# A change to a kernel

A Trainium2 kernel in Tile. Each change is traced through the code before it is run; then its result is given, and at the end why.

## The inputs

From the reference program:

~~~python
D_MODEL = 1024
BATCH = 1
SEQ = 1024
DEPTH = 2
CTX_LEN = 256
GRID_W = 64
MIX_W = D_MODEL
FOURIER_W = MIX_W // 4
FOURIER_GROUPS = 4
FOURIER_GD = FOURIER_W // FOURIER_GROUPS
POOL_W = MIX_W // 4
POOL_WINDOWS = (2, 4, 8, 16)
POOL_GD = POOL_W // len(POOL_WINDOWS)
ATTN_W = MIX_W - FOURIER_W - POOL_W
QK_DIM = 64
V_DIM = 2 * QK_DIM
N_HEADS = ATTN_W // V_DIM
QK_W = N_HEADS * 2 * QK_DIM
Q_BLOCK = 128
ROPE_THETA = 10000.0
EPS = 1e-6
A_OFF = 0
B_OFF = A_OFF + FOURIER_W
Q_OFF = B_OFF + POOL_W
K_OFF = Q_OFF + QK_W
V_OFF = K_OFF + QK_W
G_OFF = V_OFF + ATTN_W
IN_W = G_OFF + MIX_W
DEPTH_2 = 1
CHUNK = 64
SUB = 16
N_SUB = CHUNK // SUB
A_HEADS = 8
A_DK = 128
A_KEY = A_HEADS * A_DK
A_DV = D_MODEL // A_HEADS
B_HEADS = 4
B_KEY = D_MODEL // 2
B_DK = B_KEY // B_HEADS
B_DV = D_MODEL // B_HEADS
B_RANK = 16
B_GATE_NORM = 16.0
C_HEADS = 8
C_DK = 128
C_KEY = C_HEADS * C_DK
C_DV = D_MODEL // C_HEADS
C_CONV = 4
C_QKV = 2 * C_KEY + D_MODEL
D_FF = 4 * D_MODEL
def setup_inputs(seed=0):
    out = dict(first_inputs(seed))
    for name, value in second_inputs(seed + 1).items():
        if name != "x":
            out[name + "_2"] = value
    return out
def setup_inputs(seed=0):
    import zlib
    import numpy as np
    out = dict(_drawn_inputs(seed))
    spreads = {}
    factors = {'qk_norm_g': 8.0, 'lam_vecs': 2.81, 'subln_g': 3.789}
    for name, (base, spread) in spreads.items():
        noise = np.random.default_rng([zlib.crc32(name.encode()), seed]).standard_normal(out[name].shape)
        drawn = base * np.exp(spread * noise) if base else spread * noise
        out[name] = jnp.asarray(drawn.astype(out[name].dtype))
    for name, factor in factors.items():
        out[name] = (out[name] * factor).astype(out[name].dtype)
    return out
~~~

## The kernel

This version passes the check below. Parts that the changes do not touch are left out, as marked.

~~~python
import math
from contextlib import ExitStack, nullcontext
import numpy as np
import concourse.bass as bass
import concourse.tile as tile
from concourse import mybir
F32 = mybir.dt.float32
F32R = mybir.dt.float32r
I32 = mybir.dt.int32
AF = mybir.ActivationFunctionType
ALU = mybir.AluOpType
AX = mybir.AxisListType
ADD, SUB, MUL, MAX, MIN = ALU.add, ALU.subtract, ALU.mult, ALU.max, ALU.min
D = 1024
KT = 8
TX = 1024
TC = 256
T = TX + TC
NTT = T // 128
SEG = ((0, 512), (512, 512), (1024, 256))
# ... lines 21 to 32 stand in the diff
def shape_tables():
    t = {}
    t["ident"] = np.eye(128, dtype=np.float32)
    rows = TX // 64
    row = np.repeat(np.arange(rows), 64).astype(np.float32)
    col = np.tile(np.arange(64), rows).astype(np.float32)
    inv = (np.float32(10000.0) ** (-np.arange(0, 32, 2, dtype=np.float32) / np.float32(32))).astype(np.float32)
    ar, ac = row[:, None] * inv[None], col[:, None] * inv[None]
    ang = np.concatenate([ar, ar, ac, ac], axis=-1).astype(np.float64)
    cos, sin = np.cos(ang).T, np.sin(ang).T
    sign = np.where(np.arange(64) % 32 < 16, -1.0, 1.0)[:, None]
    rope = np.stack([np.tile(cos, (2, 1)), np.tile(sin * sign, (2, 1))], 1)
    t["rope"] = np.ascontiguousarray(rope.astype(np.float32))
    for n, L in (("dft_x", TX), ("dft_c", TC)):
        i = np.arange(L // 2)
        a = 2 * np.pi * ((i[:, None] * i[None]) % L) / L
        t[n] = (np.stack([np.cos(a), np.sin(a)]) / np.sqrt(L)).astype(np.float32)
    i = np.arange(64)
    a = 2 * np.pi * ((i[:, None] * i[None]) % 64) / 64
    z = np.zeros((2, 128, 128))
    for g in range(2):
        z[0, g * 64:g * 64 + 64, g * 64:g * 64 + 64] = np.cos(a) / 8
        z[1, g * 64:g * 64 + 64, g * 64:g * 64 + 64] = -np.sin(a) / 8
    t["dft_ch"] = z.astype(np.float32)
    inv_w = np.zeros((128, 2))
    edge = np.ones((128, 2, 16))
    for tl in range(2):
        for g in range(2):
            w = (2, 4, 8, 16)[tl * 2 + g]
            lo, hi = w // 2, w - w // 2 - 1
            p = slice(g * 64, g * 64 + 64)
            inv_w[p, tl] = 1.0 / w
            for j in range(lo):
                edge[p, tl, j] = w / (j + hi + 1)
            for j in range(16 - hi, 16):
                edge[p, tl, j] = w / (16 - j + lo)
    t["pool_t"] = np.concatenate([inv_w, edge.reshape(128, 32)], 1).astype(np.float32)
    j, i = np.arange(128)[:, None], np.arange(128)[None]
    t["tri"] = np.stack([j <= i, j + 0 * i >= 0], 1).astype(np.float32)
    t["dmin"] = np.where(i >= j, 0.0, -1e30).astype(np.float32)
    i, j = np.arange(32)[:, None], np.arange(32)[None]
    lv = [i == j] + [(i // m == j // m + 1) & (j // m % 2 == 0) for m in (1, 2, 4, 8, 16)]
    t["lvmask"] = np.tile(np.stack([m.T for m in lv], 1), (4, 1, 1)).astype(np.float32)
    ind = np.zeros((128, 14))
    ind[:, 10] = ind[:, 13] = 1
    ind[:64, 0] = 1 / 64
    ind[64:, 1] = 1 / 64
    ind[:, 2:4] = 1
    ind[:, 4] = -0.5
    for n, L in enumerate((TX, TC)):
        ind[:, 6 + 2 * n] = 1 / np.sqrt(L)
        ind[:, 7 + 2 * n] = -1 / np.sqrt(L)
    t["ind"] = ind.astype(np.float32)
    return t
ORDER = "E0 O S1 T0 H0 M1 XP XT PA XH XO T1 DV S0 W E1 H1 PB M0 k T2 H2 R Q L2 PC k XR k"
LAG = 3
SOON, EARLY = 600, 2
AHEAD, NAHEAD = 100, 2
LATE = dict(w4=("yt", "ym", "mix", "xn"), w2=("sssq", "ssacc", "ntt", "xts"))
SMALL = ("nms", "nrs", "ntmp")
FIRST = 4
AFT = 5
CTX = 1, 5
NA, N2 = 1, 3
class Tiles:
    def __init__(self, tiles):
        self.tiles = tiles
    def __getitem__(self, i):
        t = self.tiles[i[1]]
        return t[i[0], i[2]] if len(i) > 2 else t
class Model:
    def __init__(self, tc, a, out, ctx, dbg=None, stop=None):
        self.tc, self.nc, self.a, self.out, self.ctx = tc, tc.nc, a, out, ctx
        self.dbg = dbg or (lambda *x: None)
        self.stop = stop
        self.turns = {}
        self.late = []
    def grid(self, name, shape, *counts):
        if not counts:
            return self.dr.tile(shape, F32, name=name)
# ... lines 113 to 162 left out
        mm(ps, a[0], b[0], start=first, stop=False)
        mm(ps, a[0], b[1], start=False, stop=False)
        mm(ps, a[1], b[0], start=False, stop=last)
# ... lines 166 to 176 left out
    def proceed(self, stages=None):
# ... lines 178 to 182 left out
        if stages:
            self.late.append(stages)
# ... lines 185 to 330 left out
    def load_x(self, x, g, ss, sp, tp):
        nc, a = self.nc, self.a
        off, ln = SEG[g]
        for t in range(ln // 128):
# ... lines 335 to 347 left out
            nc.scalar.activation(out=sq, in_=st, func=AF.Square, accum_out=ss[:, i:i + 1])
# ... lines 349 to 353 left out
        V = nc.vector
# ... lines 355 to 386 left out
        V.tensor_tensor(out=m, in0=pt, in1=b.unsqueeze(2).to_broadcast([128, 4, 2]), op=ADD)
# ... lines 388 to 395 left out
    def rms_bcast(self, xk, ln):
        nc, sp = self.nc, self.np_
        acc = sp.tile([128, 512], F32, tag="ssacc", name="ssacc", bufs=1)[:, :ln]
        for k in range(8):
            if k == 0:
                nc.scalar.activation(out=acc, in_=xk[0], func=AF.Square)
                continue
            sq = sp.tile([128, 512], F32, tag="sssq", name="sssq", bufs=2)[:, :ln]
            nc.scalar.activation(out=sq, in_=xk[k], func=AF.Square)
            nc.vector.tensor_tensor(out=acc, in0=acc, in1=sq, op=ADD)
        nt = ln // 128
        ps = self.npp.tile([128, 4, 2], F32, tag="st", name="st", bufs=1)
# ... lines 408 to 419 left out
        self.nc.tensor.matmul(ps, col.to_broadcast([128, 128]), self.ident, start=True, stop=True)
    def norm_mod(self, l, xk, g, rs=None):
# ... lines 422 to 426 left out
        for k in range(8):
# ... lines 428 to 430 left out
            if rs is not None and k % 2:
                nc.scalar.activation(out=tt, in_=tt, func=AF.Identity, bias=shift)
                acts.append(nc.scalar.activation(out=h[0][:, k], in_=tt, func=AF.Copy))
# ... lines 434 to 447 left out
    def layer(self, l):
# ... lines 449 to 461 left out
        def more(n=1):
            for _ in range(n):
                while open_:
                    next(open_.pop(), 0)
                if left:
                    with self.tc.issue_after(self.mark.ins):
                        open_.append(self.mod_stages(*left.pop(0), mw, tp, 5, True, "fo", 5))
                        next(open_[0])
        with ExitStack() as es:
# ... lines 471 to 522 left out
            for t in range(NTT):
                v.append(vp.tile([128, 512], F32, tag=f"v_f{t}", name="v_f"))
# ... lines 525 to 562 left out
    def load_y(self, yp, y_d, g, ks, n=8, m=3, sp=None):
# ... lines 564 to 566 left out
        for k in ks:
# ... lines 568 to 573 left out
            hi.append(yh)
            lo.append(yl)
        return hi, lo
    def qk_evac(self, l, kind, head, g, ps, qk_d, rope, sp, late, tp):
        nc = self.nc
        V = nc.vector
# ... lines 580 to 587 left out
        nc.scalar.activation(out=sq, in_=ps, func=AF.Square)
# ... lines 589 to 601 left out
        V.tensor_scalar(out=ms, in0=stp[:, :nt].rearrange("p t m -> p m t"), scalar1=EPS, scalar2=None, op0=ADD)
# ... lines 603 to 617 left out
        V.tensor_tensor(out=w, in0=st, in1=bc, op=MUL)
# ... lines 619 to 632 left out
    def attention(self, l, es, ak, ps_s, qk_d, v, g_d, y_d, upd):
        nc = self.nc
        V, G, mm = nc.vector, nc.gpsimd, nc.tensor.matmul
# ... lines 636 to 641 left out
        def prep(hd):
# ... lines 643 to 645 left out
            for m in range(2):
# ... lines 647 to 649 left out
                todo.append((t[:, 0:2], qk_d[hd][m][0:2].rearrange("i u d t -> (u d) i t")))
                todo.append((t[:, 2, :TQ], qk_d[hd][m][2, :, :, :TQ].rearrange("u d t -> (u d) t")))
# ... lines 652 to 700 left out
        def turn_h(t, i):
            if t and i < len(t.grp):
                n = t.grp[i]
                if t.qt % 2 == 0:
                    t.parts.append(self.ring(sp, [128, n, 256], F32, f"p_f{n}", 4 if n == 4 else 2))
# ... lines 706 to 721 left out
        for hd in range(4):
            for qt in range(8):
                steps.append(tile_of(hd, qt, steps[-1].parts if qt % 2 else []))
# ... lines 725 to 742 left out
        def step(i):
# ... lines 744 to 753 left out
            def ocopy():
                if done:
# ... lines 756 to 760 left out
                    if done.qt in (3, 7):
                        ends.append([i, key, done.qt])
# ... lines 763 to 768 left out
            def turn_hx():
                t = cx[2]
                if t:
                    if t.qt == 8:
                        t.parts.append(sp.tile([128, 2, 256], F32, tag="p_x", name="p_x", bufs=1))
# ... lines 774 to 780 left out
            def ocopy_x():
                if cp:
# ... lines 783 to 785 left out
                    ends.append([i + 6 - CTX[1], key, 9])
# ... lines 787 to 809 left out
            def square():
                for e, j, a in each():
                    if j == 0:
                        e.append(self.norm_square(*a, g_d))
# ... lines 814 to 830 left out
    def norm_square(self, hd, t0, n, oT, sp, g_d):
# ... lines 832 to 836 left out
        nc.scalar.activation(out=sq[:, :ln], in_=oT[:, :ln], func=AF.Square)
# ... lines 838 to 843 left out
        V = self.nc.vector
# ... lines 845 to 849 left out
        V.scalar_tensor_tensor(out=ms, in0=ps[:, 2, 0:2 * n:2], scalar=1.0 / 128, in1=tmp, op0=MUL, op1=ADD)
# ... lines 851 to 864 left out
        V, G = nc.vector, nc.gpsimd
# ... lines 866 to 984 left out
    def home(self, tag):
        if tag == "y":
            return self.hp
        return self.mp if tag in {RING.get(n, home) for home, names in LATE.items() for n in names} else self.mq
    def wt(self, name, shape=None, dt=F32):
        tag = RING.get(name, "w4")
        return self.home(tag).tile(shape or [128, TX], dt, tag=tag, name=name, bufs=BUFS[tag])
    def wh(self, name, shape=None, dt=F32):
        tag = RING.get(name, "w2")
# ... lines 994 to 996 left out
    def mixer(self, es):
# ... lines 998 to 1017 left out
        end = 1 + max(i for i, n in enumerate(MIX_LAST.split()) if n not in LAST)
        for p, order in zip(range(4), (MIX, MIX, MIX, MIX_LAST)):
# ... lines 1020 to 1068 left out
    def m_n(self, p):
# ... lines 1070 to 1075 left out
        sm = self.wt("sm")[0:32]
# ... lines 1077 to 1084 left out
        z, e = ([self.wt(n) for _ in range(4)] for n in ("bz", "be"))
# ... lines 1086 to 1105 left out
    def gates(self, p, g0, br, f):
# ... lines 1107 to 1111 left out
        for tt in range(4):
# ... lines 1113 to 1118 left out
            sg = self.wh("gs", [128, 2, 256])
# ... lines 1120 to 1131 left out
    def out_norm(self, o, p, f0, br, eps, dv):
        nc = self.nc
        V = nc.vector
# ... lines 1135 to 1137 left out
        if new:
            for i in range(n):
                h["y"][f0 + i] = self.wt(f"y{f0 + i}", [128, 8, 128])
        for cs in (slice(0, 4), slice(4, 8)) if p == 3 and br == 2 else (slice(0, 8),):
            nt = cs.stop - cs.start
            gt = []
            for i in range(n):
                t = self.wt("gt", [128, 8, 128])[:, cs] if nt == 8 else self.wh("gth", [128, 4, 128])
                nc.sync.dma_start(out=t, in_=self.g2_d[br][2 * p + f0 + i][:, cs])
                gt.append(t)
            ss = [self.st("on_ss", [128, 8])[:, :nt] for _ in o]
            ms, rs, tmp = (self.st(f"on_{k}", [128, 8])[:, :nt] for k in ("ms", "rs", "tmp"))
            for i, ot in enumerate(o):
                for c in range(nt):
                    junk = self.st("on_j", [128, 128], bufs=2)
                    nc.scalar.activation(out=junk, in_=ot[:, cs.start + c], func=AF.Square, accum_out=ss[i][:, c:c + 1])
# ... lines 1154 to 1169 left out
    def m_Y(self, p, f):
# ... lines 1171 to 1173 left out
        for g in range(2):
# ... lines 1175 to 1179 left out
            else:
                t = self.wt("yt", [128, 2, 512], F32R)
# ... lines 1182 to 1190 left out
    def m_Aq(self, p):
        nc = self.nc
        q = self.heads[p]["aq"] = [self.wt("aq") for _ in range(2)]
# ... lines 1194 to 1204 left out
    def m_Af(self, p):
        nc = self.nc
        f_, k = self.heads[p]["af"], self.heads[p]["ak"] = [[self.wt(n) for _ in range(2)] for n in ("af", "ak")]
# ... lines 1208 to 1215 left out
    def m_Av(self, p):
# ... lines 1217 to 1220 left out
        v = self.heads[p]["av"] = [self.wt("v0", [128, 8, 128]) for _ in range(2)]
# ... lines 1222 to 1227 left out
    def m_Bk(self, p):
        qk = self.heads[p]["bqk"] = [self.wt("bq"), self.wt("bk")]
# ... lines 1230 to 1234 left out
    def m_GB(self, p):
        h = self.heads[p]
        z = self.wt("bz")
# ... lines 1238 to 1240 left out
    def values(self, cols, v=None, segs=(0, 1)):
        v = v or [self.wt("v", [128, 8, 128]) for _ in range(2)]
# ... lines 1243 to 1247 left out
    def gla(self, q_, P_, k_, v, o):
        nc = self.nc
        V, G, mm = nc.vector, nc.gpsimd, nc.tensor.matmul
        ndv = len(v)
        o += [self.wt("o", [128, 8, 128]) for _ in range(ndv)]
# ... lines 1253 to 1344 left out
        V = nc.vector
        ps = self.tpp.tile([128, 8, 32], F32, tag="tp", name="dsp")
# ... lines 1347 to 1352 left out
        V.tensor_tensor(out=x, in0=ps[:, :, 16:24], in1=ab[:, 1].unsqueeze(1).to_broadcast([128, 8, 8]), op=ADD)
# ... lines 1354 to 1356 left out
        V.scalar_tensor_tensor(out=x, in0=x, scalar=0.0, in1=e, op0=MAX, op1=ADD)
        ea = mp.tile([128, 8], F32, name="ds_ea")
        nc.scalar.activation(out=ea, in_=ab[:, 0], func=AF.Exp)
        V.scalar_tensor_tensor(out=x, in0=x, scalar=-1.0, in1=ea.unsqueeze(1).to_broadcast([128, 8, 8]), op0=MUL, op1=MUL)
# ... lines 1361 to 1364 left out
        V.tensor_copy(out=bb, in_=ps2)
        self.bcum = bb[:, 0].rearrange("p (a b) -> p a b", b=8)
        kd = mp.tile([128, 64], F32, name="ds_kd")
        V.tensor_tensor(out=kd, in0=bb[:, 1], in1=bb[:, 0], op=SUB)
# ... lines 1369 to 1377 left out
        V.tensor_copy(out=two[:, 0], in_=self.bcum.rearrange("p c h -> p h c"))
        V.tensor_scalar(out=two[:, 1], in0=self.eb.rearrange("p c h -> p h c"), scalar1=-1.0, scalar2=None, op0=MUL)
# ... lines 1380 to 1382 left out
        V.tensor_copy(out=rows, in_=tp)
        self.dec_d = self.dr.tile([2, 8, TX], F32, name="dec_d")
        nc.sync.dma_start(out=self.dec_d.rearrange("j h (c t) -> (j h c) t", t=128), in_=rows)
    def conv(self, p, part):
        nc, V = self.nc, self.nc.vector
        out = [self.wt("cvo") for _ in range(2)]
# ... lines 1389 to 1407 left out
    def sumsq_tokens(self, t, nm):
        nc = self.nc
        ps = self.tpp.tile([128, 8, 2], F32, tag="tp", name=nm)
        for g in range(2):
            sq = self.wh("sqt")
            nc.scalar.activation(out=sq, in_=t[:, 512 * g:512 * g + 512], func=AF.Square)
# ... lines 1414 to 1428 left out
    def m_CP(self, p, f):
        nc = self.nc
        V, G, mm = nc.vector, nc.gpsimd, nc.tensor.matmul
# ... lines 1432 to 1434 left out
        d = self.wt("D", [128, 8, 128])
# ... lines 1436 to 1441 left out
        kd = self.wt("kd", [128, 8, 128])
# ... lines 1443 to 1449 left out
        for c in range(8):
            junk = self.st("on_j", [128, 128], bufs=2)
            nc.scalar.activation(out=junk, in_=kd[:, c], func=AF.Square, accum_out=ms[:, c:c + 1])
        V.tensor_scalar(out=ms, in0=ms, scalar1=EPS, scalar2=None, op0=ADD)
        bR, nk = (h[n][f] for n in ("bR", "nk"))
        V.reciprocal(out=bR, in_=ms)
        V.tensor_tensor(out=bR, in0=bR, in1=self.beta[:, :, hd], op=MUL)
        G.tensor_tensor(out=kd, in0=kd, in1=self.kds[:, :, hd:hd + 1].to_broadcast([128, 8, 128]), op=MUL)
        m_ = self.wt("Mt", [128, 8, 128])
# ... lines 1459 to 1470 left out
        V.tensor_tensor(out=nk, in0=ms, in1=rs, op=MUL)
        h["Mt"][f], h["D"][f], h["KD"][f] = m_, d, kd
    def m_I(self, p):
        nc = self.nc
        V, G = nc.vector, nc.gpsimd
        md, ud = self.heads[p]["md"], self.heads[p]["ud"]
        mr = self.wt("mr", [128, 32, 32])
# ... lines 1478 to 1493 left out
    def m_U(self, p, f):
        nc = self.nc
        V, G, mm = nc.vector, nc.gpsimd, nc.tensor.matmul
        h = self.heads[p]
        ud, Mt = h["ud"], h["Mt"][f]
        u = self.wt("U", [128, 8, 128])
# ... lines 1500 to 1521 left out
        V.tensor_scalar(out=t[32:64, :, 0:32], in0=tp[32:64], scalar1=-1.0, scalar2=None, op0=MUL)
        for b in (0, 2):
            V.tensor_scalar(out=u[32 * b:32 * b + 32, :, 32 * b + 32:32 * b + 64], in0=up[32 * b:32 * b + 32], scalar1=-1.0, scalar2=None, op0=MUL)
        yp = self.lvp.tile([128, 8, 64], F32, tag="lv", name="yp64")
        for c in range(8):
            mm(yp[64:128, c], Mt[0:64, c, 64:128], t[0:64, c], start=True, stop=True, tile_position=(0, 64))
        V.tensor_copy(out=yb[64:128], in_=yp[64:128])
        up = self.lvp.tile([128, 8, 64], F32, tag="lv", name="up64")
        for c in range(8):
            mm(up[0:64, c], yb[64:128, c], u[64:128, c, 64:128], start=True, stop=True, tile_position=(64, 0))
        V.tensor_scalar(out=u[0:64, :, 64:128], in0=up[0:64], scalar1=-1.0, scalar2=None, op0=MUL)
        h["U"][f] = u
    def m_CQ(self, p, f):
        nc = self.nc
        V, mm = nc.vector, nc.tensor.matmul
        h = self.heads[p]
        kT, vT, qT, D = (h[n] for n in ("kT", "vT", "qT", "D"))
        hd = 2 * p + f
        v = h["cv"][f] = self.wt("cvt", [128, 8, 128])
        for g in range(2):
            tp = self.tpp.tile([128, 4, 128], F32, tag="tp", name="vtp")
            for j in range(4):
                c = 4 * g + j
                nc.tensor.transpose(tp[:, j], vT[f][:, c * 128:(c + 1) * 128], self.ident)
            cs = slice(4 * g, 4 * g + 4)
            V.tensor_tensor(out=v[:, cs], in0=tp, in1=h["nk"][f][:, cs].unsqueeze(2).to_broadcast([128, 4, 128]), op=MUL)
        ps = self.sumsq_tokens(qT[f], "qss")
        ep = self.st("c_eps", [128, 8], bufs=4)
        V.tensor_scalar(out=ep, in0=ps[:, :, 0], scalar1=EPS, scalar2=EPS * 128, op0=ADD, op1=MUL)
        h["eps"][f] = ep
        PT = D[f]
        qd = h["qd"][f] = self.wt("qd")
        nc.sync.dma_start(out=qd, in_=self.dec_d[1, hd].partition_broadcast(128))
        for g in range(2):
            cs = slice(4 * g, 4 * g + 4)
            qk = self.lvp.tile([128, 4, 128], F32, tag="lv", name="qk")
            for j in range(4):
                c = 4 * g + j
                s = slice(c * 128, c * 128 + 128)
                mm(qk[:, j], kT[f][:, s], qT[f][:, s], start=True, stop=True)
            V.tensor_tensor(out=PT[:, cs], in0=qk, in1=D[f][:, cs], op=MUL)
            s = slice(512 * g, 512 * g + 512)
            nc.gpsimd.tensor_tensor(out=qd[:, s], in0=qT[f][:, s], in1=qd[:, s], op=MUL)
    def m_D(self, p, f):
        nc = self.nc
        V, mm = nc.vector, nc.tensor.matmul
        h = self.heads[p]
        hd = 2 * p + f
        kT, KD, U, PT, qd, v = (h[n][f] for n in ("kT", "KD", "U", "D", "qd", "cv"))
        o = h["oC"][f] = self.wt("co", [128, 8, 128])
        st = None
        for c in range(8):
            cs = slice(c * 128, c * 128 + 128)
            if c % 4 == 0:
                ops = self.op_.tile([128, 4, 128], F32, tag="o", name="cops")
            if c:
                rp = self.spp.tile([128, 128], F32, tag="s", name="rp")
                mm(rp, kT[:, cs], st, start=True, stop=True)
                r = self.st("c_r", [128, 128], bufs=3)
                V.scalar_tensor_tensor(out=r, in0=rp, scalar=self.eb[:, c, hd:hd + 1], in1=v[:, c], op0=MUL, op1=ADD)
            else:
                r = v[:, c]
            xp = self.spp.tile([128, 128], F32, tag="s", name="xp")
            mm(xp, U[:, c], r, start=True, stop=True)
            vn = self.st("c_vn", [128, 128], bufs=3)
            V.tensor_scalar(out=vn, in0=xp, scalar1=h["bR"][f][:, c:c + 1], scalar2=None, op0=MUL)
            dst = ops[:, c % 4]
            if c:
                mm(dst, qd[:, cs], st, start=True, stop=False)
            mm(dst, PT[:, c], vn, start=c == 0, stop=True)
            if c % 4 == 3:
                nc.scalar.activation(out=o[:, c - 3:c + 1], in_=ops, func=AF.Copy)
            if c < 7:
                sp = self.spp.tile([128, 128], F32, tag="s", name="csp")
                mm(sp, KD[:, c], vn, start=True, stop=True)
                new = self.st("c_st", [128, 128], bufs=3)
                if c == 0:
                    V.tensor_scalar(out=new, in0=sp, scalar1=-1.0, scalar2=None, op0=MUL)
                else:
                    V.scalar_tensor_tensor(out=new, in0=st, scalar=self.al[:, c, hd:hd + 1], in1=sp, op0=MUL, op1=SUB)
                st = new
            if c % 4 == 3:
# ... lines 1604 to 1617 stand in the diff
        y = [Tiles(o["y"][j] + [self.heads[3]["yt"][f, g][j] for f in range(2)]) for j in range(2)]
        for wb in range(4):
            t = self.wt("mix", [128, 2, 512])
            o["mix"] += [t[:, 0], t[:, 1]]
            def evac(f, g, ps):
                self.nc.vector.tensor_copy(out=t[:, f], in_=ps)
            self.proj_fm([self.a["w_out_2"][0][:, 256 * wb:256 * wb + 256]], {g: y}, (g,), evac)
            yield
    def o_N(self, g):
        nc, V = self.nc, self.nc.vector
        off, ln = SEG[g]
        mix = self.mo[g]["mix"]
        bp = self.rms_bcast(mix, ln)
        x2 = self.mo[g]["x2"] = []
        for k in range(8):
            if k % 2 == 0:
                t = self.wt("xn", [128, 2, 512])
                nc.scalar.dma_start(out=t, in_=self.x_d[2][:, k:k + 2, off:off + ln])
            x = t[:, k % 2]
            V.scalar_tensor_tensor(out=mix[k], in0=mix[k], scalar=self.vec["ln_mix_post_2"][:, k:k + 1], in1=bp, op0=MUL, op1=MUL)
            nc.gpsimd.tensor_tensor(out=x, in0=x, in1=mix[k], op=ADD)
            self.dbg(f"xm_{k}_{g}", x)
            x2.append(x)
        self.new_h(g)
        self.norm_gain(x2, self.vec["ln_mlp_pre_2"], g)
    def o_X(self, g):
        nc = self.nc
        off, x2 = SEG[g][0], self.mo[g]["x2"]
        for t in range(4):
            for q in range(2):
                ps = self.tpp.tile([128, 4, 128], F32, tag="tp", name="xtp")
                for j in range(4):
                    nc.tensor.transpose(ps[:, j], x2[4 * q + j][:, t * 128:(t + 1) * 128], self.ident)
                st = self.wh("xts")
                nc.scalar.activation(out=st, in_=ps.rearrange("p a b -> p (a b)"), func=AF.Copy)
                nc.scalar.dma_start(out=self.x2_t[off // 128 + t][:, 512 * q:512 * q + 512], in_=st)
    def mlp(self):
        nc, a = self.nc, self.a
        V = nc.vector
        with ExitStack() as es:
            self.pp = self.pool("pp", bufs=4, space=PSUM, ctx=es)
            gp = self.pool("hid", ctx=es)
            ap = self.pool("dnp", space=PSUM, ctx=es)
            fp = self.fp
            for th in range(2):
                for fh in range(2):
                    hid = []
                    for wb in range(8):
# ... lines 1666 to 1672 stand in the diff
                            V.tensor_tensor(out=hl, in0=r, in1=hh.bitcast(F32), op=SUB)
                            hid.append((hh, hl))
                        c0 = 2048 * fh + 256 * wb
                        with self.tc.high_priority(offset=AHEAD) if th + fh == 0 and wb < NAHEAD else nullcontext():
                            self.proj_fm([a["w_up_2"][0][:, c0:c0 + 256]], self.h, (th,), evac_u)
                    if fh == 0:
                        acc = [gp.tile([128, D], F32, tag=f"acc{t}", name=f"acc{t}", bufs=1) for t in range(4)]
                        ss = gp.tile([128, 4, 2], F32, tag="ss", name="ss", bufs=2)
                    if th + fh == 0:
                        lnp = gp.tile([128, D], F32, name="lnp")
                        nc.scalar.dma_start(out=lnp, in_=a["ln_mlp_post_2"][0].partition_broadcast(128))
                    for ob in range(2):
                        os_ = slice(512 * ob, 512 * ob + 512)
                        ps = [ap.tile([128, 512], F32, tag=f"dn{t}", name=f"dn{t}", bufs=1) for t in range(4)]
                        for kk in range(16):
                            r0 = 2048 * fh + 128 * kk
                            w = self.split_wide(a["w_down_2"][0][r0:r0 + 128, os_])
                            for t in range(4):
                                ts = slice(128 * t, 128 * t + 128)
                                self.mm3(ps[t], (hid[kk][0][:, ts], hid[kk][1][:, ts]), w, kk == 0, kk == 15)
                        for t in range(4):
                            d = acc[t][:, os_]
                            if fh == 0:
                                V.tensor_copy(out=d, in_=ps[t])
                                continue
                            V.tensor_tensor(out=d, in0=d, in1=ps[t], op=ADD)
                            sq = gp.tile([128, 512], F32, tag="fsq", name="fsq", bufs=2)
                            nc.scalar.activation(out=sq, in_=d, func=AF.Square, accum_out=ss[:, t, ob:ob + 1])
                            nc.gpsimd.tensor_tensor(out=d, in0=d, in1=lnp[:, os_], op=MUL)
                ms, rs, tmp = (gp.tile([128, 4], F32, tag=f"f{n}", name=f"f{n}", bufs=2) for n in ("ms", "rs", "tmp"))
                V.tensor_reduce(out=ms, in_=ss, axis=AX.X, op=ADD)
                V.tensor_scalar(out=ms, in0=ms, scalar1=1.0 / D, scalar2=EPS, op0=MUL, op1=ADD)
                self.rsqrt(rs, ms, tmp)
                for t in range(4):
                    row = 512 * th + 128 * t
                    xt = (self.wt("y0") if t % 2 else gp.tile([128, D], F32, tag="fx", name="fx", bufs=2))
                    nc.sync.dma_start(out=xt, in_=self.x2_t[row // 128])
                    V.scalar_tensor_tensor(out=xt, in0=acc[t], scalar=rs[:, t:t + 1], in1=xt, op0=MUL, op1=ADD)
                    nc.sync.dma_start(out=self.out[0, row:row + 128], in_=xt)
        self.h_es.close()
_INS = [
    "x", "c", "ctx", "c_ctx", "norm_g", "w_mod", "b_mod", "w_in", "w_fourier", "w_pool", "pool_scale", "qk_norm_g",
    "lam_vecs", "subln_g", "w_out", "ln_mix_pre_2", "ln_mix_post_2", "ln_mlp_pre_2", "ln_mlp_post_2", "w_in_2",
    "hgrn_lb_logits_2", "gla_w_gk_2", "gla_b_gk_2", "gdn_conv_2", "gdn_a_log_2", "gdn_dt_bias_2",
    "hgrn_onorm_2", "gla_onorm_2", "gdn_onorm_2", "w_out_2", "w_up_2", "w_down_2",
]
_OUTS = [((1, 1024, 1024), "float32")]
def kernel(**inputs):
    import concourse.bacc as _bacc
    from concourse.bass_utils import run_bass_kernel_spmd as _run
    nc = _bacc.Bacc("TRN2", target_bir_lowering=False, num_devices=1)
    arrays, args = {}, {}
    given = {name: inputs[name] for name in _INS}
    given.update(shape_tables())
    for name, value in given.items():
        v = np.ascontiguousarray(value)
        arrays[f"in_{name}_dram"] = v
        args[name] = nc.dram_tensor(f"in_{name}_dram", v.shape, mybir.dt.from_np(v.dtype), kind="ExternalInput").ap()
    shape, dtype = _OUTS[0]
    out = nc.dram_tensor("out_0_dram", shape, mybir.dt.from_np(np.dtype(dtype)), kind="ExternalOutput").ap()
    with tile.TileContext(nc, schedule_with_timeline_sim=True) as tc, ExitStack() as ctx:
        Model(tc, args, out, ctx).build()
    r = _run(nc, [arrays], core_ids=[0])
    return r.results[0]["out_0_dram"]
~~~

## The check

Each version is built for the chip and then run in the instruction-level simulator with its race detector on. The run must end, and the outputs must be finite and agree with the reference within bounds. A version can fail by a data race, a semaphore race, a deadlock, NaN or inf, wrong values, a read of memory that it has not written, or a refusal by the build. The simulator fills memory that was never written with NaN and refuses most reads of bytes that still belong to an earlier tile. Tile gives a tile its slot at its first write; tiles of one tag take their slots in the order in which the code first writes them, while other ready work may be reordered; a deadlock over slots is found when the kernel is built.

## Change 1, to the kernel above

~~~diff
--- before.py
+++ after.py
@@ -21,12 +21,12 @@
 EPS = 1e-6
 HILO, RAW = 6, 4
 BUFS = dict(w4=16, w2=8, y=2, gs=2, sqt=1)
-MIX = ("Aq Af GA0 GA0 gA0 gA1 n Bk GA1 GA1 NA0 NA1 Bv GB gB0 GB gB1 Ck CP0 CP1 NB Cv I Cq U0 gA0+ CQ0 D0 D0 "
-        "U1 CQ1 D1 gC1 D1 gA1+ gC0 NC0 NC1 Y0 Y0 Y1 Av+ Y1")
+MIX = ("Aq Af GA0 gA0 GA0 Bk GA1 gA1 GA1 n NA0 NA1 Bv GB gB0 GB gB1 Ck CP0 CP1 Cv I Cq NB U0 gC0 CQ0 D0 D0 U1 CQ1 D1 "
+       "gC1 D1 Av+ Aq+ NC0 NC1 Y0 Y0 Y1 Y1")
 MIX_FIRST = "Av Aq Av Aq"
-MIX_LAST = ("Af Aq Av GA0 GA0 Bk GA1 NA0 GA1 Bv NA1 GB GB Ck CP0 CP1 Cv I gB1 Cq U0 U1 CQ0 D0 D0 CQ1 gB0 gC0 D1 "
-        "gC1 NB NC1 NC0 D1 L0 Y0 Y1 P0 NC0 NC1 P0 Y0 P0 P0 Y1 N0 X0 L1 P1 P1 P1 P1 N1 X1")
-RING = {"y0": "y", "y1": "y", "v0": "y", "gs": "gs", "sqt": "sqt"}
+MIX_LAST = ("Af Aq Av GA0 gA0 GA0 Bk GA1 gA1 NA0 GA1 Bv NA1 GB GB Ck CP0 CP1 Cv I gB1 Cq U0 U1 CQ0 D0 D0 CQ1 gB0 gC0 D1 "
+            "gC1 NB NC1 NC0 D1 L0 Y0 Y1 P0 NC0 NC1 P0 Y0 P0 P0 Y1 L1 N0 X0 P1 P1 P1 P1 N1 X1")
+RING = {"y0": "y", "y1": "y", "v0": "y", "ye": "y", "gs": "gs", "sqt": "sqt"}
 LAST = "L0 L1 P0 P1 N0 N1 X0 X1".split()
 PSUM = bass.MemoryType.PSUM
 ENGINES = {mybir.EngineType.PE, mybir.EngineType.Activation, mybir.EngineType.DVE, mybir.EngineType.Pool}
@@ -1604,14 +1604,12 @@
                 yield
     def o_L(self, g):
         off, ln = SEG[g]
-        y = []
-        for j in range(2):
-            ts = []
-            for k in range(0, 6, 2):
-                t = self.wt("ym", [128, 2, 512], F32R)
+        y = [[], []]
+        for k in range(0, 6, 2):
+            for j in range(2):
+                t = self.wt("ye" if g and k == 0 else "ym", [128, 2, 512], F32R)
                 self.nc.gpsimd.dma_start(out=t, in_=self.y2_d[j][k // 2][:, :, off:off + ln])
-                ts += [t[:, 0], t[:, 1]]
-            y.append(ts)
+                y[j] += [t[:, 0], t[:, 1]]
         self.mo[g] = dict(y=y, mix=[])
     def o_P(self, g):
         o = self.mo[g]
@@ -1666,7 +1664,7 @@
                         def evac_u(f, g, ps):
                             r = fp.tile([128, 512], F32, tag="mr", name="mr", bufs=3)
                             nc.scalar.activation(out=r, in_=ps, func=AF.Relu)
-                            V.tensor_tensor(out=r, in0=r, in1=ps, op=MUL)
+                            nc.scalar.activation(out=r, in_=r, func=AF.Square)
                             i = len(hid)
                             hh, hl = ((fp if i < FIRST else gp).tile([128, 512], F32R, tag=f"{n}{i}", name=n, bufs=1) for n in ("hid_hi", "hid_lo"))
                             nc.scalar.activation(out=hh, in_=r, func=AF.Copy)
~~~

### Trace

1. The hunks in order.
   - `MIX`: `gA0`, `gA1`, `gC0`, `n`, `NB` move. `gA0+` and `gA1+` go, `Aq+` is new, and `Av+` now stands before `NC0 NC1 Y0 Y0 Y1 Y1`. Tags w4, w2, gs and y.
   - `MIX_LAST`: gains `gA0` and `gA1`, and `L1` moves ahead of `N0`.
   - `RING`: `"ye"` joins ring `y` (2 slots).
   - `o_L`: loops swapped; for g=1, k=0 the two tiles come from `ye`.
   - `evac_u`: the second step becomes `activation(out=r, in_=r, func=AF.Square)` on tag `mr`.

2. Gates against their readers. `out_norm` loads `self.g2_d[br][2 * p + f0 + i]`, so each gate must be produced before its N stage.
   - In the new `MIX`: `gA0`, `gA1` precede `NA0`; `gB0`, `gB1` precede `NB`; `gC0`, `gC1` precede `NC0`.
   - In `MIX_LAST`, the lost `gA0+`/`gA1+` of the third pass are replaced by `gA0` and `gA1` ahead of `NA0`.
   - Every gate retains a producer ahead of its reader.

3. `n` now follows `Bk` and `GA1`. It takes four `bz` and four `be`, plus `sm`, all w4: 9 slots. Live by then are two `bq`/`bk` tiles and two A outputs `o`, so 13 of 16. `GB`, the stage whose printed line also allocates `bz`, still comes later. Whether `m_Bk` reads anything from `m_n` lies in left-out lines; `MIX_LAST` has no `n` at all.

4. `NB` after `Cq` holds two B `o` tiles longer. Counting w4 by the printed names: `cvo` for k 2, `D` 2, `kd` 2, `Mt` 2, `o` 2, `cvo` for v 2, `cvo` for q 2 make 14, and `gt` 2 makes 16 if `mr` has been released after `I`. `MIX_LAST` places `NB` later still, after `D0` and `CQ1`, and that part of it is the working order. No excess shows here.

5. `o_L`. With k = 0, 2, 4 outer and j inner, `y[0]` and `y[1]` each still receive blocks 0, 1, 2 in order, which is what `Tiles(o["y"][j] + ...)` needs.
   - The `ye` shape [128, 2, 512] is 4096 bytes per partition, the same as `y0` at [128, 8, 128].
   - `L1` follows the last `Y1`, so both `y` tiles of pass 3 have had their reading stages by then.
   - The next users of the ring, `self.wt("y0")` in `mlp`, come after all of `P1`.
   - w4 around `L1`: `mix` 4, `yt` 4, `ym` 4, then `xn` 4, at most 16 even with no `yt` released; the six old `ym` end with the last `P0`. Closed by these counts.

6. `evac_u`. `r = relu(ps)`, then `r*r`. The old product was `relu(ps)*ps`, and the two are equal for either sign. `r` is SBUF fp32, a legal ScalarE operand, and `r` is first written by the `Relu` line above. This also removes a PSUM read by VectorE, so no wait becomes stricter.

7. Now the moved `Av+`. Ring `y` holds `y0`, `y1` and `v0`, with `y=2`. Who owns the two slots when `Av+` comes? `out_norm` writes `h["y"][f0 + i] = self.wt(f"y{f0 + i}", ...)` for the first branch (NA); B and C add to it; the Y stages consume it. So the pass's `y0` and `y1` own both slots from `NA` to the last `Y`.
   - The printed line of `m_Av` takes `[self.wt("v0", [128, 8, 128]) for _ in range(2)]`: two tiles from that same ring; whether the next pass reaches it lies in left-out lines.
   - If it does, in the old order `Y0 Y0 Y1 Av+ Y1`, the first `v0` would have `y0`'s slot, and the second would wait for the one remaining `Y1` step.
   - In the new order both `v0` first writes would then wait for `Y0 Y0 Y1 Y1`, which themselves need `NC0` and `NC1`, all later in the code.

8. Is that alone a cycle? Later code may be scheduled while `v0` waits, provided it needs nothing behind it. What do `NC0` and `NC1` need? For p<3, `cs` is `slice(0, 8)`, so nt is 8 and the gate tile is `self.wt("gt", [128, 8, 128])`: name `gt` is not in `RING`, hence tag w4, with a `nc.sync.dma_start` as first write. Under the stated rule, the first write of `gt` must follow the first writes of earlier w4 tiles.

9. Which w4 tiles stand between? `Aq+` does: `self.heads[p]["aq"] = [self.wt("aq") for _ in range(2)]`, name `aq`, tag w4. So `gt` cannot get its slot before both `aq` tiles are first written, whatever free slots there are.

10. Can `aq` be written while `v0` is blocked? Both stages are projections whose results leave through PSUM. If they share a PSUM tag or weight staging tag, the projection tiles of `Aq+` queue behind those of `Av+`. An `Av+` PSUM tile would be released only by its evacuation into `v0`, which would have no slot. With a few buffers the ring then fills.
    - First trip, p=0: a `v0` of p=1 would wait for `y0`, `y1` of p=0.
    - These wait for `Y0`/`Y1`, which wait for `NC0`/`NC1`.
    - These wait for `gt`, which waits for `aq` of p=1.
    - `aq` would wait for a projection buffer, which would wait for the evacuation into `v0`. The chain closes.
    - p=1 and p=2 repeat it.

11. What is not printed: the body of `mixer` that interprets `+`, the lines of `m_Av` ahead of its tiles, and the pool used by the two projections. A yield in `m_Av` before its first `v0` write, or separate buffers, would break the chain. The ring `y` part and the w4 order part rest on printed names. In the old code no `aq` stood between `Av+` and the `gt` tiles of the same pass, so the old order never met this.

12. Weighing. The `evac_u` and `o_L` changes close, and the gate order closes. The exposed place is `Av+ Aq+ NC0 NC1 Y0 Y0 Y1 Y1`: if the next pass takes `v0`, blocked `v0` tiles hold the projection path, `aq` behind it holds the w4 order, and the `gt` tiles that would free ring `y` stand behind `aq`. The forecast is a slot cycle found at build, with room for a pass if the unseen lines of `m_Av` defer the writes.

Verdict before the run: it deadlocks (chance of passing: 37 in 100).

### Result

The version passed the check. It also gave the right result on a Trainium2 chip.

## Why change 1 passed

A near version produced NaN or inf:

~~~text
NonfiniteError: g2_d_0_6_14433 has 131072 nan elements, 100%
~~~

From that version to this one:

~~~diff
--- before.py
+++ after.py
@@ -25,6 +25,6 @@
        "gC1 D1 Av+ Aq+ NC0 NC1 Y0 Y0 Y1 Y1")
 MIX_FIRST = "Av Aq Av Aq"
-MIX_LAST = ("Af Aq Av GA0 GA0 Bk GA1 NA0 GA1 Bv NA1 GB GB Ck CP0 CP1 Cv I gB1 Cq U0 U1 CQ0 D0 D0 CQ1 gB0 gC0 D1 "
-        "gC1 NB NC1 NC0 D1 L0 Y0 Y1 P0 NC0 NC1 P0 Y0 P0 P0 Y1 L1 N0 X0 P1 P1 P1 P1 N1 X1")
+MIX_LAST = ("Af Aq Av GA0 gA0 GA0 Bk GA1 gA1 NA0 GA1 Bv NA1 GB GB Ck CP0 CP1 Cv I gB1 Cq U0 U1 CQ0 D0 D0 CQ1 gB0 gC0 D1 "
+            "gC1 NB NC1 NC0 D1 L0 Y0 Y1 P0 NC0 NC1 P0 Y0 P0 P0 Y1 L1 N0 X0 P1 P1 P1 P1 N1 X1")
 RING = {"y0": "y", "y1": "y", "v0": "y", "ye": "y", "gs": "gs", "sqt": "sqt"}
 LAST = "L0 L1 P0 P1 N0 N1 X0 X1".split()
~~~

The place most easily broken is the gate schedule of the last pass. `out_norm` loads `self.g2_d[br][2 * p + f0 + i]` for each head, so some earlier stage must write that DRAM tile. Here `gA0+` and `gA1+` leave `MIX`, where they evidently made the A gates ahead for a later pass. For p=3 the line that keeps it right is the new `MIX_LAST`, with `gA0` after the first `GA0` and `gA1` after `GA1`, both ahead of `NA0` and `NA1`.

The near version keeps `MIX_LAST` without these two entries. Its run stops with `g2_d_0_6_14433 has 131072 nan elements, 100%`: branch 0, index 6, which is `2 * p + f0 + i` at p=3 for the first head. 131072 is 128·8·128, the whole tile that `gt` loads, so nothing had written it; the simulator fills unwritten memory with NaN. Index 7 would likely fail the same way (not run).

The rule comes from the code and the message: each gate tile needs a producer stage before its N stage.

Squaring `r` after `Relu` equals the old product. That the `v0`, `aq` and `gt` order holds no slot cycle is shown by the build passing, not by a printed line.

The trace in hindsight. Step 2 reached the real risk and closed it properly. Step 10 went wrong: "If they share a PSUM tag or weight staging tag" is a supposition, yet "The chain closes" follows as if it were established. No printed line shows `Av+` and `Aq+` sharing a buffer that `v0` blocks, and step 12 still forecast a build deadlock from it.

Step 9's link by tag order follows the stated rule if `Aq+` first writes both `aq` tiles, which stands in left-out lines. That order can hold `gt` up for good only if `aq` is itself blocked, which was never shown. The printed code supported no verdict of a cycle there.

To carry over. When a stage that produces a DRAM tile is removed from one pass's order string, check that every pass whose later stage loads that tile, the last pass included, still has a producer ahead of the load. Do not forecast a slot cycle on a shared buffer that no printed line shows.
